# A change to a kernel

A Trainium2 kernel in Tile. Each change is traced through the code before it is run; then its result is given, and at the end why.

## The inputs

From the reference program:

~~~python
D_MODEL = 2048
BATCH = 1
SEQ = 256
DEPTH = 1
GRID_W = 64
CTX_LEN = 256
EPS = 1e-6
ATT_HEADS = 16
ATT_KV_HEADS = 4
ATT_GROUP = ATT_HEADS // ATT_KV_HEADS
ATT_HEAD_DIM = 128
ATT_WIDTH = ATT_HEADS * ATT_HEAD_DIM
ATT_KV_WIDTH = ATT_KV_HEADS * ATT_HEAD_DIM
WINDOW = 128
Q_BLOCK = 128
ROPE_BASE = 10000.0
HG_HEADS = 16
HG_EXPAND = 128
HG_HEAD_V = 128
HG_FDIM = HG_HEADS * HG_EXPAND
HG_VDIM = HG_HEADS * HG_HEAD_V
CHUNK = 64
LB_REST_INIT = 1.5
N_BRANCH = 2
OFF_ATT_Q = 0
OFF_ATT_K = OFF_ATT_Q + ATT_WIDTH
OFF_ATT_V = OFF_ATT_K + ATT_KV_WIDTH
OFF_ATT_G = OFF_ATT_V + ATT_KV_WIDTH
OFF_HG_Q = OFF_ATT_G + ATT_WIDTH
OFF_HG_FF = OFF_HG_Q + HG_FDIM
OFF_HG_FB = OFF_HG_FF + HG_FDIM
OFF_HG_I = OFF_HG_FB + HG_FDIM
OFF_HG_G = OFF_HG_I + HG_VDIM
OFF_MERGE = OFF_HG_G + HG_VDIM
IN_COLS = OFF_MERGE + N_BRANCH * D_MODEL
kernel_name = 'hybrid_hgrn2_swa_sink_block'
_drawn_inputs = setup_inputs
def setup_inputs(seed: int = 0) -> dict:
    key = jax.random.key(seed)
    ks = jax.random.split(key, 17)
    f32 = jnp.float32
    nrm = lambda k, shape: jax.random.normal(k, shape, dtype=f32)
    return {
        'x': nrm(ks[0], (BATCH, SEQ, D_MODEL)),
        'c': nrm(ks[1], (BATCH, D_MODEL)),
        'ctx': nrm(ks[2], (BATCH, CTX_LEN, D_MODEL)),
        'c_ctx': nrm(ks[3], (D_MODEL,)),
        'w_ada': nrm(ks[4], (DEPTH, D_MODEL, 3 * D_MODEL)) * (0.5 * D_MODEL ** -0.5),
        'b_ada': nrm(ks[5], (DEPTH, 3 * D_MODEL)) * 0.02,
        'norm_gain': 1.0 + 0.02 * nrm(ks[6], (DEPTH, D_MODEL)),
        'w_in': nrm(ks[7], (DEPTH, D_MODEL, IN_COLS)) * D_MODEL ** -0.5,
        'b_merge': nrm(ks[8], (DEPTH, N_BRANCH, D_MODEL)) * 0.02,
        'lb_logits_fwd': (0.1 * nrm(ks[9], (DEPTH + 1, HG_FDIM))).at[-1].add(LB_REST_INIT),
        'lb_logits_bwd': (0.1 * nrm(ks[10], (DEPTH + 1, HG_FDIM))).at[-1].add(LB_REST_INIT),
        'hgrn_norm_gain': 1.0 + 0.02 * nrm(ks[11], (DEPTH, HG_VDIM)),
        'w_o_hgrn': nrm(ks[12], (DEPTH, HG_VDIM, D_MODEL)) * HG_VDIM ** -0.5,
        'sink_logits': nrm(ks[13], (DEPTH, ATT_HEADS)) * 0.5,
        'w_o_attn': nrm(ks[14], (DEPTH, ATT_WIDTH, D_MODEL)) * ATT_WIDTH ** -0.5,
        'w_out': nrm(ks[15], (DEPTH, D_MODEL, D_MODEL)) * D_MODEL ** -0.5,
        'final_norm_gain': 1.0 + 0.02 * nrm(ks[16], (D_MODEL,)),
    }
def setup_inputs(seed=0):
    import zlib
    import numpy as np
    out = dict(_drawn_inputs(seed))
    spreads = {}
    factors = {'ctx': 6.502,
     'c_ctx': 3.121,
     'b_ada': 5.965,
     'norm_gain': 8.0,
     'b_merge': 21.596,
     'lb_logits_fwd': 2.936,
     'lb_logits_bwd': 2.984,
     'hgrn_norm_gain': 39.943,
     'sink_logits': 8.0,
     'final_norm_gain': 8.418}
    for name, (base, spread) in spreads.items():
        noise = np.random.default_rng([zlib.crc32(name.encode()), seed]).standard_normal(out[name].shape)
        drawn = base * np.exp(spread * noise) if base else spread * noise
        out[name] = jnp.asarray(drawn.astype(out[name].dtype))
    for name, factor in factors.items():
        out[name] = (out[name] * factor).astype(out[name].dtype)
    return out
~~~

## The kernel

This version passes the check below. Parts that the changes do not touch are left out, as marked.

~~~python
from contextlib import ExitStack
import concourse.bass as bass
import concourse.tile as tile
from concourse import mybir
from concourse._compat import with_exitstack
F32 = mybir.dt.float32
F32R = mybir.dt.float32r
U8 = mybir.dt.uint8
AF = mybir.ActivationFunctionType
ALU = mybir.AluOpType
PSUM = bass.MemoryType.PSUM
P = 128
D = 2048
T = 256
KT = D // P
HD = 128
EPS = 1e-6
NEG = -3.0e38
PRIO = 100000
C_Q, C_K, C_V, C_G = 0, 2048, 2560, 3072
C_HQ, C_FF, C_FB, C_HI, C_HG = 5120, 7168, 9216, 11264, 13312
C_MA, C_MB = 15360, 17408
K_ID = 0
K_COS = 128
K_SIN = K_COS + 2 * HD
K_TRI = K_SIN + 2 * HD
K_END = K_TRI + 2 * P
LEVELS = (1, 2, 4, 8, 16, 32, 64)
@with_exitstack
def block_kernel(ctx: ExitStack, tc: tile.TileContext, x, c, cx, c_ctx, w_ada, b_ada, norm_gain, w_in,
                 b_merge, lb_f, lb_b, hg_gain, w_oh, sink, w_oa, w_out, fin_gain, cst, msk, out):
    nc = tc.nc
    pe, act, dve, pool = nc.tensor, nc.scalar, nc.vector, nc.gpsimd
    def pl(name, bufs=1, **kw):
        return tc.tile_pool(name=name, bufs=bufs, **kw)
    few = ctx.enter_context(pl("few", side="right"))
    fp = ctx.enter_context(pl("fp", side="right"))
    pad = ctx.enter_context(pl("pad"))
    base = ctx.enter_context(pl("base"))
    wp = ctx.enter_context(pl("wp"))
    pj = ctx.enter_context(pl("pj", 4, space=PSUM))
    ps = ctx.enter_context(pl("ps", 1, space=PSUM))
    def row_bcast(src, n):
        return bass.AP(src.tensor, src.offset, [[0, P], [1, n]])
    def wload(w, row0, nk, col0, ncol, rp=None):
        raw = (rp or wp).tile([P, 1024], F32, tag="raw", name="raw", bufs=8 if rp else 4)
        rv = raw[:, : len(col0) * nk * ncol].rearrange("p (g k c) -> p g k c", g=len(col0), k=nk)
        for g, co in enumerate(col0):
            nc.sync.dma_start(rv[:, g], w[row0: row0 + nk * P, co: co + ncol].rearrange("(k p) c -> p k c", p=P))
        return raw, rv
    def wchunk(w, row0, nk, col0, ncol):
        cl = col0 if isinstance(col0, tuple) else (col0,)
        raw, rv = wload(w, row0, nk, cl, ncol)
        h = wp.tile([P, 1024], F32R, tag="wh", name="wh", bufs=3)
        lo = wp.tile([P, 1024], F32R, tag="wl", name="wl", bufs=3)
        n = len(cl) * nk * ncol
        with tc.high_priority(PRIO):
            act.activation(h[:, :n], raw[:, :n], AF.Copy)
            dve.tensor_tensor(lo[:, :n], raw[:, :n], h[:, :n].bitcast(F32), op=ALU.subtract)
        parts = [(h[:, g * nk * ncol: (g + 1) * nk * ncol].rearrange("p (k c) -> p k c", k=nk),
                  lo[:, g * nk * ncol: (g + 1) * nk * ncol].rearrange("p (k c) -> p k c", k=nk)) for g in range(len(cl))]
        return parts if isinstance(col0, tuple) else parts[0]
    def mm3(o, s, m, first, last):
        pe.matmul(o, s[0], m[0], start=first, stop=False)
        pe.matmul(o, s[0], m[1], start=False, stop=False)
        pe.matmul(o, s[1], m[0], start=False, stop=last)
    def bank(name="pj"):
        return pj.tile([P, 512], F32, tag="pj", name=name)
    def proj_tok_g(w, col0, src, toks):
        banks = [bank() for _ in toks]
        for k0 in range(0, KT, 2):
            h, lo = wchunk(w, k0 * P, 2, col0, 512)
            for i, t in enumerate(toks):
                for j in range(2):
                    mm3(banks[i], src(k0 + j, t), (h[:, j, :], lo[:, j, :]), k0 + j == 0, k0 + j == KT - 1)
            yield len(toks) * 6 * 512
        return banks
    def result(g):
        while True:
            try:
                next(g)
            except StopIteration as e:
                return e.value
    def proj_tok(*a):
        return result(proj_tok_g(*a))
    def proj_col_chunk(banks, ch, k0, ntok, nk=4, j0=0):
        h, lo = ch
        for i in range(2):
            cs = slice(i * P, (i + 1) * P)
            for j in range(j0, j0 + nk):
                kt = k0 + j
                mm3(banks[i][:, :ntok], (h[:, j, cs], lo[:, j, cs]), (xH[:, kt, :ntok], xL[:, kt, :ntok]),
                    kt == 0, kt == KT - 1)
    def proj_col_g(w, col0, ntok):
        banks = [bank() for _ in range(2)]
        for k0 in range(0, KT, 4):
            proj_col_chunk(banks, wchunk(w, k0 * P, 4, col0, 256), k0, ntok)
            yield 24 * ntok
        return banks
    cs = few.tile([P, K_END], F32, name="cs")
    ident = cs[:, K_ID: K_ID + P]
    mk = pad.tile([P, 8, P], U8, name="mk")
    mhalf = pad.tile([P, 8], F32, name="mhalf")
    pool.memset(mhalf, -0.5)
    xH = base.tile([P, KT, 512], F32R, tag="xH", name="xH")
    xL = base.tile([P, KT, 512], F32R, tag="xL", name="xL")
    cols = pad.tile([P, P], F32, name="cols")
    lbc = pad.tile([P, 4, 16], F32, name="lbc")
    turn = [0]
    def alt():
        turn[0] ^= 1
        return f"al{turn[0] + 1}"
    def rstd_of(ss, n, rs):
        w = ss.shape[1]
        pool.tensor_scalar(rs, ss, 1.0 / n, EPS, op0=ALU.mult, op1=ALU.add)
        pool.tensor_tensor(rs, rs, mhalf[:, :w], op=ALU.pow)
    def x_st(kt, t):
        sl = slice(t * P, (t + 1) * P)
        return xH[:, kt, sl], xL[:, kt, sl]
    def contract(lhs, load, w, rp):
        pa = ps.tile([P, 512], F32, tag="al1", name="pa")
        n = w // P
        for k0 in range(0, KT, 4):
            mv = []
            for g in range(4):
                if g == len(mv):
                    mv += load(k0 + g)
                pe.matmul(pa[32 * g: 32 * g + 32, :w], lhs[:, k0 + g, :], mv[g], start=k0 == 0, stop=k0 == KT - 4,
                          tile_position=(0, 32 * g))
            yield
        part = base.tile([P, 512], F32, tag="bb", name="part", bufs=2)
        with tc.high_priority(2 * PRIO):
            act.activation(part[:, :w], pa[:, :w], AF.Copy)
        yield
        tq = ps.tile([P, 512], F32, tag="tp", name="tq")
        for q in range(n):
            pe.transpose(tq[:, q * P: (q + 1) * P], part[:, q * P: (q + 1) * P], ident)
        red = rp.tile([P, 4, 2], F32, tag="red", name="red", bufs=2)
        with tc.high_priority(2 * PRIO):
            dve.tensor_reduce(red[:, :n], tq[:, :w].rearrange("p (q g r) -> p q r g", q=n, g=4)[:, :, 0:2, :],
                              mybir.AxisListType.X, ALU.add)
        return red[:, :n]
    def gate_chunk(acc, g, k0):
        wr = wload(w_ada, k0 * P, 2, (4096 + 512 * g,), 512)[1][:, 0]
        for j in range(2):
            cc = cg[:, k0 + j: k0 + j + 1]
            if k0 + j == 0:
                dve.tensor_scalar(acc, wr[:, j, :], cc, None, op0=ALU.mult)
            else:
                dve.scalar_tensor_tensor(acc, wr[:, j, :], cc, acc, op0=ALU.mult, op1=ALU.add)
    def gate_end(acc, g):
        tq = ps.tile([P, 512], F32, tag="tp", name="tqg")
        for q in range(4):
            pe.transpose(tq[:, q * P: (q + 1) * P], acc[:, q * P: (q + 1) * P], ident)
        red = pad.tile([P, 4], F32, tag="redg", name="redg")
        dve.tensor_reduce(red, tq.rearrange("p (q k) -> p q k", q=4), mybir.AxisListType.X, ALU.add)
        gv = gcol[:, 4 * g: 4 * g + 4]
        dve.tensor_tensor(gv, red, gv, op=ALU.add)
    cg = pad.tile([P, KT], F32, name="cg")
    gcol = few.tile([P, KT], F32, name="gcol")
    biasF = few.tile([P, 6, 2], F32, name="biasF")
    raw_f = [fp.tile([P, 2, 512], F32, tag=tg, name="rawf", bufs=nb) for tg, nb in (("F0", 2), ("F1", 1), ("F0", 2))]
    with pl("st", reuse_waits="tile") as st:
        cT = st.tile([P, KT, 32], F32, name="cT")
        shT = st.tile([P, KT, 32], F32, name="shT")
        X = st.tile([P, 4, D], F32, name="X")
        rows = st.tile([48, P], F32, name="rows")
        rows2 = st.tile([80, P], F32, name="rows2")
        crow = st.tile([48, P], F32, name="crow")
        rv = lambda a: a.rearrange("(r p) -> r p", p=P)
        with tc.high_priority(3 * PRIO):
# ... lines 172 to 175 left out
            csig = st.tile([32, P], F32, name="csig")
            act.activation(csig, crow[:32], AF.Sigmoid)
            dve.tensor_tensor(crow[:32], csig, crow[:32], op=ALU.mult)
            tp = ps.tile([P, 512], F32, tag="tp", name="tp")
            pe.transpose(tp[:, :48], crow, ident[:48, :48])
            dve.tensor_copy(gcol, tp[:, 32:48])
            dve.tensor_copy(cg, tp[:, 0:16])
# ... lines 183 to 190 left out
        tp = ps.tile([P, 512], F32, tag="tp", name="tp")
# ... lines 192 to 194 left out
        ssx = st.tile([P, 4], F32, name="ssx")
        ssy = st.tile([P, 4, 4], F32, name="ssy")
        rsx = st.tile([P, 4], F32, name="rsx")
        def turn_x(i):
            for n in range(4):
                junk = base.tile([P, 512], F32, tag="sm", name="junk", bufs=3)
# ... lines 201 to 223 left out
        scl = st.tile([P, KT, 2], F32, name="scl")
        def modulation(s, k, n):
            w = n * P
            def load(kt):
                return [m[0] for m in columns(w_ada, kt, 1024 // w, (s * D + k * P,), w)]
            red = yield from contract(cT, load, w, st)
            bcol = cols[:, 16 * s + k: 16 * s + k + n].unsqueeze(2).to_broadcast([P, n, 2])
            with tc.high_priority(2 * PRIO):
                if s == 0:
                    dve.tensor_tensor(shT[:, k: k + n, 0:2], red, bcol, op=ALU.add)
                else:
# ... lines 235 to 237 left out
                    dve.tensor_tensor(mv, mv, ngc, op=ALU.mult)
        def columns(w, kt, nk, col0, ncol):
            rv_ = wload(w, kt * P, nk, col0, ncol, st)[1]
            return [[rv_[:, g, j, :] for g in range(len(col0))] for j in range(nk)]
        def halves(t):
            return [t[:, i * T: (i + 1) * T].rearrange("p (a t) -> p a t", a=2) for i in range(2)]
        def scaled(kt):
            with tc.high_priority(2 * PRIO):
                for i, (h, lo) in enumerate(zip(halves(xH[:, kt, :]), halves(xL[:, kt, :]))):
                    xv_ = X[:, 2 * i: 2 * i + 2, kt * P: (kt + 1) * P]
                    sc = scl[:, kt, i: i + 1]
                    act.activation(h, xv_, AF.Copy, scale=sc)
                    dve.scalar_tensor_tensor(lo, xv_, sc, h.bitcast(F32), op0=ALU.mult, op1=ALU.subtract)
        def shifted(kt):
            xm = base.tile([P, 512], F32, tag="sm", name="xm", bufs=3)
            with tc.high_priority(2 * PRIO):
                for i, m in enumerate(halves(xm)):
                    xv_ = X[:, 2 * i: 2 * i + 2, kt * P: (kt + 1) * P]
                    dve.tensor_scalar(m, xv_, scl[:, kt, i: i + 1], shT[:, kt, i: i + 1], op0=ALU.mult, op1=ALU.add)
                act.activation(xH[:, kt, :], xm, AF.Copy)
                dve.tensor_tensor(xL[:, kt, :], xm, xH[:, kt, :].bitcast(F32), op=ALU.subtract)
        def bounds():
            tb = ps.tile([P, 512], F32, tag="tp", name="tp")
# ... lines 261 to 263 left out
            lm = st.tile([P, 2, 16], F32, name="lm")
            le = st.tile([P, 2, 2, 16], F32, name="le")
# ... lines 266 to 273 left out
        def first_pieces(first, kts):
            for kt in kts:
                if kt % 2 == 0:
                    chs["p"] = wchunk(w_in, kt * P, 2, (C_FF, C_FB), 256)
                if kt % 4 == 0:
                    chs["q"] = wchunk(w_in, kt * P, 4, C_FF + 256, 256)
                proj_col_chunk(first[0], chs["p"][0], kt - kt % 2, 512, 1, kt % 2)
                yield
                proj_col_chunk(first[1], chs["p"][1], kt - kt % 2, 512, 1, kt % 2)
                yield
                proj_col_chunk(first[2], chs["q"], kt - kt % 4, 512, 1, kt % 4)
                yield
        def shift_bias(cols0, w, q0):
            nk = 1024 // (w * len(cols0))
            def load(kt):
                rv_ = wload(w_in, kt * P, nk, cols0, w, st)[1]
                return [rv_[:, :, j, :] if len(cols0) > 1 else rv_[:, 0, j, :] for j in range(nk)]
            n = w * len(cols0) // P
            red = yield from contract(shT, load, w * len(cols0), st)
            dve.tensor_copy(biasF[:, q0: q0 + n, :], red)
        def take(g, n):
            for _ in range(n):
                next(g, None)
        def then(*gs):
            for g in gs:
                yield from g
                yield
        UNITS = ((0, 2), (2, 4), (6, 4), (10, 4), (14, 2))
        chs = {}
        with tc.manual_schedule(engines={mybir.EngineType.PE, mybir.EngineType.SP}):
# ... lines 304 to 309 left out
            first = [(bank(), bank()), (bank(), bank()),
                     tuple(ps.tile([P, 512], F32, tag=tg, name="pf") for tg in ("o", "al2"))]
# ... lines 312 to 331 left out
            for b3, dst in zip(first, raw_f):
                for i in range(2):
                    if i:
                        dve.tensor_copy(dst[:, i, :], b3[i])
                    else:
                        act.activation(dst[:, i, :], b3[i], AF.Copy)
            last = modulation(0, 12, 4)
            add = then(shift_bias((C_FF, C_FB), 256, 0), shift_bias((C_FF + 256,), 256, 4))
            hi = proj_tok_g(w_in, C_HI, x_st, range(4))
            for k0, (g_, steps) in zip(range(0, KT, 2), ((last, 4), (last, 1), (last, 9), (add, 0), (add, 4), (add, 1),
                                                         (add, 5), (add, 1))):
                next(hi)
                take(g_, steps)
                if k0 == 4:
                    for kt in range(12, KT):
                        shifted(kt)
            bv0 = result(hi)
            take(add, 99)
            nc.sync.dma_start(cs[:, P:], cst[:, P:])
        mkf = wp.tile([P, 1024], F32, tag="raw", name="mkf", bufs=4)
# ... lines 352 to 354 left out
    def bias_row(row, n, late=None):
        bb = base.tile([P, 512], F32, tag="bb", name="bb", bufs=2)
        if late is not None:
            pool.tensor_copy(bb[:, 0:1], late)
        nc.gpsimd.dma_start(bb, row_bcast(b_merge[row: row + 1, n * 512: (n + 1) * 512], 512))
        return bb
    hp = ctx.enter_context(pl("hg", reuse_waits="tile"))
    bH = hp.tile([P, KT, T], F32R, name="bH")
    bL = hp.tile([P, KT, T], F32R, name="bL")
    zero = few.tile([P, 1], F32, name="zero")
    pool.memset(zero, 0.0)
    zeros = zero.to_broadcast([P, T])
    def forget(banks, d, h0, F, bias=None):
        for i in range(2):
            sg = base.tile([P, 512], F32, tag="sm", name="sg", bufs=3)
            if bias is None:
                act.activation(sg, banks[i], AF.Sigmoid)
            else:
                for r in range(2):
                    ts = slice(r * T, (r + 1) * T)
                    act.activation(sg[:, ts], F[:, i, ts], AF.Sigmoid, bias=biasF[:, bias + i, r: r + 1])
            dve.tensor_scalar(F[:, i, :], sg, lbc[:, 2 + d, h0 + i: h0 + i + 1],
                              lbc[:, d, h0 + i: h0 + i + 1], op0=ALU.mult, op1=ALU.add)
    def pair(g, p, grp, F, banks_q):
        h0 = 4 * g + 2 * p
        v, vc, _ = grp
        A = hp.tile([P, 4, 512], F32, tag="A", name="A")
        X2 = hp.tile([P, 2048], F32, tag="X2", name="X2")
        E = X2[:, :1024].rearrange("p (d h t) -> p d h t", d=2, h=2)
        qk = hp.tile([P, 2, 512], F32, tag="qk", name="qk")
        qT, ksum = qk[:, 0, :], qk[:, 1, :]
        Kmt = hp.tile([P, 2, 512], F32, tag="Km", name="Kmt")
        def v3(ap):
            return ap.rearrange("p (h t) -> p h t", h=2)
        for i in range(2):
            pool.memset(E[:, 0, i, T - 1: T], 1.0)
            pool.memset(E[:, 1, i, 0:1], 1.0)
            fa = F[0][:, i, T + 1: 512]
            ea = E[:, 0, i, 0: T - 1]
            rev = lambda a: bass.AP(a.tensor, a.offset + T - 2, [list(a.ap[0]), [-1, T - 1]])
            dve.tensor_tensor_scan(rev(ea), rev(fa), zeros[:, : T - 1], 1.0, ALU.mult, ALU.add)
            dve.tensor_tensor_scan(E[:, 1, i, 1:T], F[1][:, i, T: 511], zeros[:, : T - 1], 1.0, ALU.mult, ALU.add)
        for d in range(2):
            dve.scalar_tensor_tensor(E[:, d], F[d][:, :, T:512], -1.0, E[:, d], op0=ALU.add, op1=ALU.mult)
        for d in range(2):
            act.activation(v3(A[:, 3 * d, :]), F[d][:, :, 0:T], AF.Identity, scale=-1.0, bias=1.0)
        for i in range(2):
            sg = base.tile([P, 512], F32, tag="sm", name="sgq", bufs=3)
            act.activation(sg[:, :T], banks_q[i][:, :T], AF.Sigmoid)
            dve.tensor_tensor(qT[:, i * T: (i + 1) * T], banks_q[i][:, :T], sg[:, :T], op=ALU.mult)
        dve.tensor_tensor(v3(A[:, 2, :]), v3(qT), F[0][:, :, 0:T], op=ALU.mult)
        dve.tensor_tensor(v3(A[:, 1, :]), v3(qT), F[1][:, :, 0:T], op=ALU.mult)
        dve.tensor_tensor(ksum, A[:, 0, :], A[:, 3, :], op=ALU.add)
        Af = A.rearrange("p a t -> p (a t)")
        pst = list(Af.ap[0])
        def mix(a0, da, t0, nt, b):
            return bass.AP(Af.tensor, Af.offset + a0 * 512 + t0,
                           [pst, [2 * b, nt // (2 * b)], [da * 512 + b, 2], [1, b]])
        kslot = {1: Kmt[:, 0], 2: Kmt[:, 1], 4: qk[:, 0], 8: Kmt[:, 0], 16: Kmt[:, 1], 32: qk[:, 0], 64: Kmt[:, 0]}
        qslot = {2: accT[:, 1], 4: qk[:, 1], 16: accT[:, 1], 32: qk[:, 1]}
        def copies(b):
            dst = lambda a: a.rearrange("p (n two b) -> p n two b", two=2, b=b)
            act.activation(dst(kslot[b]), mix(0, 3, 0, 512, b), AF.Copy)
            if b in qslot:
                act.activation(dst(qslot[b]), mix(1, 1, 0, 512, b), AF.Copy)
        def level(al, z, b):
            for a in range(4):
                for c in range(2):
                    s0 = a * P + 64 * c
                    t0 = s0 if b < 64 else a * P + 64 * (1 - c)
                    o = al[64 * c: 64 * c + 64, z * 256 + a * 64: z * 256 + a * 64 + 64]
                    if b == 0:
                        ky, mv = ksum[:, s0: s0 + 64], qT[:, s0: s0 + 64]
                    elif b in qslot:
                        ky, mv = kslot[b][:, s0: s0 + 64], qslot[b][:, t0: t0 + 64]
                    else:
                        ky = kslot[b][:, s0: s0 + 64]
                        mv = A[:, 2 - c, t0: t0 + 64]
                        if b < 64:
                            o = o.rearrange("p (n two b) -> p n two b", two=2, b=b)
                            mv = mix(1, 1, t0, 64, b)
                    pe.matmul(o, ky, mv, start=True, stop=True, tile_position=(0, 64 * c))
        def keep(al, z, b):
            for c in range(2):
                hf = slice(64 * c, 64 * c + 64)
                tf = hf if b < 64 else slice(64 * (1 - c), 64 * (1 - c) + 64)
                src = al[hf, z * 256: z * 256 + 256].rearrange("p (a b) -> p a b", a=4)
                if b in (0, 64):
                    act.activation(AT[hf, 0:4, tf], src, AF.Copy)
                else:
                    m = mk[hf, LEVELS.index(b), tf].unsqueeze(1).to_broadcast([64, 4, 64])
                    dve.copy_predicated(AT[hf, 0:4, tf], m, src)
        tots = {}
        def grow(b):
            n2 = 512 // (2 * b)
            if b == 1:
                even = [F[d][:, :, 0:T].rearrange("p h (n two) -> p h n two", two=2)[:, :, :, 0] for d in range(2)]
                odd = [F[d][:, :, 0:T].rearrange("p h (n two) -> p h n two", two=2)[:, :, :, 1] for d in range(2)]
            else:
                tv = tots[b].rearrange("p d (n two) -> p d n two", two=2)
                even, odd = tv[:, :, :, 0], tv[:, :, :, 1]
            toff = 1024 - 2 * 512 // b
            Tn = TT[:, toff: toff + 2 * n2].rearrange("p (d n) -> p d n", d=2)
            if b == 1:
                for d in range(2):
                    for a, par, f in ((d, 0, odd[d]), (2 + d, 1, even[d])):
                        av = v3(A[:, a, :]).rearrange("p h (n two) -> p h n two", two=2)[:, :, :, par]
                        dve.tensor_tensor(av, av, f, op=ALU.mult)
                    dve.tensor_tensor(v3(Tn[:, d, :]), even[d], odd[d], op=ALU.mult)
            else:
                for a0, par, f in ((0, 0, odd), (2, 1, even)):
                    av = A[:, a0: a0 + 2, :].rearrange("p a (n two b) -> p a n two b", two=2, b=b)[:, :, :, par, :]
                    if b == 128 and a0 == 0:
                        dve.tensor_tensor(av[:, 1], av[:, 1], f[:, 1].unsqueeze(2).to_broadcast([P, n2, b]),
                                          op=ALU.mult)
                    elif b == 128:
                        dve.tensor_tensor(av[:, 0], av[:, 0], f[:, 0].unsqueeze(2).to_broadcast([P, n2, b]),
                                          op=ALU.mult)
                    else:
                        dve.tensor_tensor(av, av, f.unsqueeze(3).to_broadcast([P, 2, n2, b]), op=ALU.mult)
                if b < 128:
                    dve.tensor_tensor(Tn, even, odd, op=ALU.mult)
            tots[2 * b] = Tn
        AT = X2[:, :1024].rearrange("p (a t) -> p a t", a=8)
        TT = X2[:, 1024:]
        def al_bank():
            return ps.tile([P, 512], F32, tag=alt(), name="al")
# ... lines 482 to 488 left out
        for d in range(2):
            tw = ps.tile([P, 512], F32, tag=alt(), name="tw")
            for i in range(2):
                for s in range(2):
                    pe.transpose(tw[:, (2 * i + s) * P: (2 * i + s + 1) * P], E[:, d, i, s * P: (s + 1) * P], ident)
            act.activation(wT[:, 4 * d: 4 * d + 4, :], tw.rearrange("p (a b) -> p a b", a=4), AF.Copy)
        yield 1.0
        so = hp.tile([P, 2, 512], F32, tag="so", name="so")
        S = so[:, 0, :].rearrange("p (d h v) -> p d h v", d=2, h=2)
        sb = ps.tile([P, 512], F32, tag=alt(), name="sb")
        for d in range(2):
            for i in range(2):
                o = sb[:, (2 * d + i) * HD: (2 * d + i + 1) * HD]
                for s in range(2):
                    pe.matmul(o, wT[:, 4 * d + 2 * i + s, :], vc[:, s, (2 * p + i) * HD: (2 * p + i + 1) * HD],
                              start=s == 0, stop=s == 1)
        act.activation(so[:, 0, :], sb, AF.Copy, scale=-1.0)
        a1 = al_bank()
        level(a1, 0, 0)
        level(a1, 1, 1)
        yield 1.0
        yield 1.0
        grow(1)
        for b in (2, 4):
            copies(b)
            grow(b)
        copies(8)
        keep(a1, 0, 0)
        keep(a1, 1, 1)
        yield 2.5
        a2, a3 = al_bank(), al_bank()
        level(a2, 0, 2)
        level(a2, 1, 4)
        level(a3, 0, 8)
        for b in (8, 16, 32):
            grow(b)
            copies(2 * b)
# ... lines 526 to 538 left out
        al = ps.tile([P, 512], F32, tag="o", name="al")
        for i in range(2):
            t0, t1 = slice(i * T, i * T + P), slice(i * T + P, (i + 1) * T)
            pe.matmul(al[:, 2 * i * P: (2 * i + 1) * P], A[:, 0, t0], A[:, 2, t1], start=True, stop=True)
            pe.matmul(al[:, (2 * i + 1) * P: (2 * i + 2) * P], A[:, 3, t1], A[:, 1, t0], start=True, stop=True)
        act.activation(AT[:, 4:8, :], al.rearrange("p (a b) -> p a b", a=4), AF.Copy)
        grow(128)
        yield 1.5
        ob = ps.tile([P, 2, 2, HD], F32, tag="o", name="ob")
        for t in range(2):
            tq = slice(t * P, (t + 1) * P)
            for i in range(2):
                o = ob[:, t, i, :]
                hv = slice((2 * p + i) * HD, (2 * p + i + 1) * HD)
                ht = slice(i * T + t * P, i * T + (t + 1) * P)
                pe.matmul(o, AT[:, 2 * i + t, :], v[:, t, hv], start=True, stop=False)
                pe.matmul(o, AT[:, 4 + 2 * i + (1 - t), :], v[:, 1 - t, hv], start=False, stop=False)
                pe.matmul(o, A[:, 2, ht], S[:, 0, i, :], start=False, stop=False)
                pe.matmul(o, A[:, 1, ht], S[:, 1, i, :], start=False, stop=True)
        srs = few.tile([P, 8], F32, tag="ss", name="ss", bufs=2)
        ss, rs = srs[:, :4], srs[:, 4:]
        ot = so[:, 1, :].rearrange("p (t h v) -> p t h v", t=2, h=2)
        for t in range(2):
            for i in range(2):
                act.activation(ot[:, t, i, :], ob[:, t, i, :], AF.Square, accum_out=ss[:, 2 * t + i: 2 * t + i + 1])
        rstd_of(ss, HD, rs)
        for t in range(2):
            for i in range(2):
                dve.scalar_tensor_tensor(ot[:, t, i, :], ob[:, t, i, :], rs[:, 2 * t + i: 2 * t + i + 1],
                                         grp[2][:, t, (2 * p + i) * HD: (2 * p + i + 1) * HD],
                                         op0=ALU.mult, op1=ALU.mult)
        def turned():
            to = ps.tile([P, 2, 2, HD], F32, tag="tp", name="to")
            for i in range(2):
                for t in range(2):
                    pe.transpose(to[:, i, t, :], ot[:, t, i, :], ident)
            for i in range(2):
                h = h0 + i
                gc = cols[:, 112 + h: 113 + h]
                tv = to[:, i].rearrange("p t v -> p (t v)")
                act.activation(bH[:, h, :], tv, AF.Copy, scale=gc)
                dve.scalar_tensor_tensor(bL[:, h, :], tv, gc, bH[:, h, :].bitcast(F32), op0=ALU.mult, op1=ALU.subtract)
        done[:] = [turned]
    done = []
    def run(g):
        for _ in g:
            pass
    STEP = 24 * 512
    def weave(g, filler):
        ahead = 0
        for want in g:
            ahead -= want * STEP
            while ahead < 0:
                got = next(filler, None)
                if got is None:
                    break
                ahead += got
        run(filler)
    def alternate(g, filler, n):
        for _ in g:
            for _ in range(n):
                next(filler, None)
        run(filler)
    def token_values(bv, grp):
        v = hp.tile([P, 2, 512], F32, tag="v", name="v")
        vc = hp.tile([P, 2, 512], F32, tag="vc", name="vc")
        for t in range(4):
            to_, from_ = (v if t < 2 else vc)[:, t % 2, :], bv[t]
            if t % 2:
                dve.tensor_copy(to_, from_)
            else:
                act.activation(to_, from_, AF.Copy)
        grp[:2] = [v, vc]
    def output_gate(bg, grp):
        grp[2] = hp.tile([P, 2, 512], F32, tag="gate", name="gate")
        for t in range(2):
            sg = base.tile([P, 512], F32, tag="sm", name="sgg", bufs=3)
            act.activation(sg, bg[t], AF.Sigmoid)
            dve.tensor_tensor(grp[2][:, t, :], bg[t], sg, op=ALU.mult)
    def gates():
        for g in range(4):
            for k0 in range(0, KT, 2):
                gate_chunk(accT[:, 0, :], g, k0)
                yield
            gate_end(accT[:, 0, :], g)
        while True:
            yield
    def inputs(n, grp, res):
        g, p = divmod(n, 2)
        h0 = 2 * n
        if n == 1:
            output_gate((yield from proj_tok_g(w_in, C_HG, x_st, range(2))), grp)
        F = [raw_f[2] if h0 == 2 and d == 0 else
             fp.tile([P, 2, 512], F32, tag=f"F{d}", name=f"F{d}", bufs=2 - d) for d in range(2)]
        if h0 > 2:
            forget((yield from proj_col_g(w_in, C_FF + h0 * HD, 512)), 0, h0, F[0])
        forget((yield from proj_col_g(w_in, C_FB + h0 * HD, 512)), 1, h0, F[1])
        if p == 0:
            bv = yield from proj_tok_g(w_in, C_HI + 512 * g, x_st, range(4))
            token_values(bv, grp)
            output_gate((yield from proj_tok_g(w_in, C_HG + 512 * g, x_st, range(2))), grp)
        res[:] = [F, (yield from proj_col_g(w_in, C_HQ + h0 * HD, T))]
    def with_gates(filler):
        for got in filler:
            count[0] += got
            if count[0] >= 3 * STEP:
                count[0] -= 3 * STEP
                next(gate)
            yield got
    def merge_inputs():
        for n in range(3):
            bm = yield from proj_tok_g(w_in, C_MA + n * 512, x_st, range(2))
            y[n] = fp.tile([P, 2, 512], F32, tag="F0" if n < 2 else "F1", name="y", bufs=2 if n < 2 else 1)
            merge_gate(bm, n, 0, y[n])
    y = [None] * 4
    def merge_gate(bm, n, row, dst):
        bb = biases.pop((row, n), None)
        if bb is None:
            bb = bias_row(row, n)
        for t in range(2):
            dve.tensor_tensor(dst[:, t, :], bm[t], bb, op=ALU.add)
            act.activation(dst[:, t, :], dst[:, t, :], AF.Sigmoid)
    with tc.manual_schedule(engines={mybir.EngineType.PE}):
        accT = fp.tile([P, 2, 512], F32, tag="acc", name="acc")
        gate, count = gates(), [0]
        grps = [[None] * 3 for _ in range(4)]
        token_values(bv0, grps[0])
        res = [raw_f[:2], None]
        forget(None, 0, 0, raw_f[0], 0)
        forget(None, 1, 0, raw_f[1], 2)
        forget(None, 0, 2, raw_f[2], 4)
        res[1] = result(proj_col_g(w_in, C_HQ, T))
        for n in range(8):
            if n == 7:
                for m in range(2):
                    biases[0, m] = bias_row(0, m, res[0][0][:, 0, 0:1])
            nxt = [None] * 2
            weave(pair(n // 2, n % 2, grps[n // 2], *res),
                  with_gates(inputs(n + 1, grps[(n + 1) // 2], nxt) if n < 7 else merge_inputs()))
            res = nxt
        for f in done:
            f()
        for _ in range(33):
            next(gate)
    def b_st(kt, t):
        sl = slice(t * P, (t + 1) * P)
        return bH[:, kt, sl], bL[:, kt, sl]
    def part_a(n):
        by = proj_tok(w_oh, n * 512, b_st, range(2))
        for t in range(2):
            dve.tensor_tensor(y[n][:, t, :], by[t], y[n][:, t, :], op=ALU.mult)
    part_a(0)
    bm = proj_tok(w_in, C_MA + 3 * 512, x_st, range(2))
    y[3] = hp.tile([P, 2, 512], F32, tag="vc", name="y")
    merge_gate(bm, 3, 0, y[3])
    for n in range(1, 4):
        part_a(n)
    XH, XL = xH[:, :, T:], xL[:, :, T:]
    def k_mov(j):
        return XH[:, 2 * j: 2 * j + 2, :], XL[:, 2 * j: 2 * j + 2, :]
    def v_st(kt, j):
        r, co = 8 + 2 * kt + j // 2, (j % 2) * HD
        return XH[:, r, co: co + HD], XL[:, r, co: co + HD]
    def split(dh, dl, src, **kw):
        act.activation(dh, src, AF.Copy, **kw)
        dve.tensor_tensor(dl, src, dh.bitcast(F32), op=ALU.subtract)
    sgb = {}
    Q_TAGS = (("v", "qk"), ("gate", "so"))
    G_TAGS = ((hp, "Km"), (fp, "acc"))
    def gt_tile(j, shape, name):
        po, tg = G_TAGS[j % 2]
        return po.tile(shape, F32, tag=tg, name=name)
    at = hp
    with tc.manual_schedule(engines={mybir.EngineType.PE}):
        sk = few.tile([P, 16], F32, name="sk")
        nc.gpsimd.dma_start(sk, row_bcast(sink, 16))
        def rope(dst, src, t):
            cos = cs[:, K_COS + t * HD: K_COS + (t + 1) * HD].unsqueeze(1).to_broadcast([P, 4, HD])
            dve.tensor_tensor(dst, src.rearrange("p (h d) -> p h d", h=4), cos, op=ALU.mult)
            tmp = base.tile([P, 4, 2, 2, 32], F32, tag="bb", name="rt", bufs=2)
            sv = src.rearrange("p (h a s d) -> p h a s d", h=4, a=2, s=2)
            sn = cs[:, K_SIN + t * HD: K_SIN + (t + 1) * HD].rearrange("p (a s d) -> p a s d", a=2, s=2)
            for s in range(2):
                dve.tensor_tensor(tmp[:, :, :, s, :], sv[:, :, :, 1 - s, :],
                                  sn[:, :, s, :].unsqueeze(1).to_broadcast([P, 4, 2, 32]), op=ALU.mult)
            tf = tmp.rearrange("p h a s d -> p h (a s d)")
            dve.tensor_tensor(dst, dst, tf, op=ALU.add)
        bk = proj_tok(w_in, C_K, x_st, range(4))
        kr = at.tile([P, 4, 4, HD], F32, tag="A", name="kr")
        for t in range(4):
            if t < 2:
                rope(kr[:, t], bk[t], t)
            else:
                act.activation(kr[:, t], bk[t].rearrange("p (h d) -> p h d", h=4), AF.Copy)
        bv = proj_tok(w_in, C_V, x_st, range(4))
        for t in range(4):
            rows = slice(8 + 2 * t, 10 + 2 * t)
            split(XH[:, rows, :], XL[:, rows, :], bv[t].rearrange("p (r c) -> p r c", r=2))
        def keys():
            for t in range(4):
                tk = ps.tile([P, 512], F32, tag="tp", name="tkk")
                for j in range(4):
                    pe.transpose(tk[:, j * P: (j + 1) * P], kr[:, t, j, :], ident)
                dst = [X[:, t // 2: 8: 2, (t % 2) * P: (t % 2 + 1) * P] for X in (XH, XL)]
                split(dst[0], dst[1], tk.rearrange("p (j t) -> p j t", j=4))
                yield
        def group_in(j, st):
            bq = yield from proj_tok_g(w_in, C_Q + 512 * j, x_st, range(2))
            def turn_q(t):
                qr = base.tile([P, 4, HD], F32, tag="bb", name="qr", bufs=2)
                rope(qr, bq[t], t)
                yield
                tk = ps.tile([P, 512], F32, tag="tp", name="tkq")
                for i in range(4):
                    pe.transpose(tk[:, i * P: (i + 1) * P], qr[:, i, :], ident)
                qh, ql = [X[:, t].rearrange("p h t -> p (h t)") for X in st["q"]]
                act.activation(qh, tk, AF.Copy, scale=HD ** -0.5)
                dve.scalar_tensor_tensor(ql, tk, HD ** -0.5, qh.bitcast(F32), op0=ALU.mult, op1=ALU.subtract)
            turning = [turn_q(t) for t in range(2)]
            next(turning[0])
            st["q"] = [at.tile([P, 2, 4, P], F32R, tag=tg, name="qTa") for tg in Q_TAGS[j % 2]]
            st["g"] = gt_tile(j, [P, 4, T], "ga")
            for hf in range(2):
                bg = [bank() for _ in range(2)]
                for k0 in range(0, KT, 4):
                    proj_col_chunk(bg, wchunk(w_in, k0 * P, 4, C_G + 512 * j + 256 * hf, 256), k0, T)
                    yield
                    if (hf, k0) == (0, 4):
                        next(turning[0], None)
                    if (hf, k0) == (0, 0):
                        next(turning[1])
                    if (hf, k0) == (0, 12):
                        next(turning[1], None)
                for i in range(2):
                    sg = base.tile([P, 512], F32, tag="bb", name="sga", bufs=2)
                    act.activation(sg[:, :T], bg[i][:, :T], AF.Sigmoid)
                    dve.tensor_tensor(st["g"][:, 2 * hf + i, :], bg[i][:, :T], sg[:, :T], op=ALU.mult)
        def attend(sts):
            prs, pTs = {}, {}
            def scores(n):
                j, t, i = n // 8, n // 4 % 2, n % 4
                h = 4 * j + i
                sc = ps.tile([P, 512], F32, tag=alt(), name="sc")
                mm3(sc.rearrange("p (a k) -> p a k", a=2), [X[:, t, i, :] for X in sts[j]["q"]], k_mov(j), True, True)
                mt = sc[:, (1 - t) * P: (2 - t) * P]
                tri = cs[:, K_TRI + t * P: K_TRI + (t + 1) * P]
                mx = few.tile([P, 4], F32, tag="mx", name="mx", bufs=4)
                dve.tensor_tensor(mt, mt, tri, op=ALU.add)
                dve.tensor_reduce(mx[:, 0:1], sc, mybir.AxisListType.X, ALU.max)
                dve.tensor_scalar(mx[:, 1:2], mx[:, 0:1], sk[:, h: h + 1], -1.0, op0=ALU.max, op1=ALU.mult)
                pr = base.tile([P, 512], F32, tag="sm", name="pr", bufs=3)
                act.activation(pr, sc, AF.Exp, bias=mx[:, 1:2], accum_out=mx[:, 2:3])
                act.activation(mx[:, 3:4], sk[:, h: h + 1], AF.Exp, bias=mx[:, 1:2])
                dve.tensor_tensor(mx[:, 2:3], mx[:, 2:3], mx[:, 3:4], op=ALU.add)
                dve.reciprocal(mx[:, 2:3], mx[:, 2:3])
                act.activation(pr, pr, AF.Copy, scale=mx[:, 2:3])
                prs[n] = pr
            def turned(n):
                i = n % 4
                if i == 0:
                    pTs[n // 4] = [at.tile([P, 4, 4, P], F32R, tag=tg, name="pT") for tg in ("A", "X2")]
                pT = pTs[n // 4]
                tk = ps.tile([P, 4, P], F32, tag="tp", name="tkp")
                for q in range(4):
                    pe.transpose(tk[:, q, :], prs[n][:, q * P: (q + 1) * P], ident)
                split(pT[0][:, :, i, :], pT[1][:, :, i, :], tk)
            def values(m):
                j, t = m // 2, m % 2
                pT = pTs[m]
                ob = ps.tile([P, 512], F32, tag="o", name="oba")
                for kt in range(4):
                    mm3(ob, v_st(kt, j), [X[:, kt].rearrange("p h t -> p (h t)") for X in pT], kt == 0, kt == 3)
                br = base.tile([P, 4, P], F32, tag="bb", name="br", bufs=2)
                dve.tensor_tensor(br, ob.rearrange("p (h t) -> p h t", h=4), sts[j]["g"][:, :, t * P: (t + 1) * P],
                                  op=ALU.mult)
                hs = slice(4 * j, 4 * j + 4)
                split(bH[:, hs, t * P: (t + 1) * P], bL[:, hs, t * P: (t + 1) * P], br)
            for n in range(35):
                if n < 32:
                    with tc.high_priority(2 * PRIO):
                        scores(n)
                yield
                with tc.high_priority(2 * PRIO):
                    if n % 4 == 2 and n > 2:
                        values(n // 4 - 1)
                    if 2 <= n < 34:
                        turned(n - 2)
                yield
        def gates_b(n):
            sgb[n] = yield from proj_tok_g(w_in, C_MB + n * 512, x_st, range(2))
        def fill(sts):
            for j in range(1, 4):
                yield from group_in(j, sts[j])
            yield from gates_b(0)
            sg0 = gt_tile(0, [P, 2, 512], "sgb")
            merge_gate(sgb[0], 0, 1, sg0)
            sgb[0] = sg0
            yield from gates_b(1)
        sts = [{} for _ in range(4)]
        alternate(keys(), group_in(0, sts[0]), 2)
        alternate(attend(sts), fill(sts), 1)
    xv = [at.tile([P, D], F32, tag=tg, name="xv") for tg in ("A", "X2")]
    fg = [at.tile([P, 1024], F32, tag=tg, name="fg") for tg in Q_TAGS[0]]
    gt = [at.tile([P, 1024], F32, tag=tg, name="gt") for tg in Q_TAGS[1]]
# ... lines 843 to 845 left out
    def part_b(n):
        by = proj_tok(w_oa, n * 512, b_st, range(2))
        for t in range(2):
            yt = base.tile([P, 512], F32, tag="sm", name="yt", bufs=3)
            dve.tensor_tensor(yt, by[t], sgb[n][:, t, :], op=ALU.mult)
            dve.tensor_tensor(y[n][:, t, :], y[n][:, t, :], yt, op=ALU.add)
            tk = ps.tile([P, 4, P], F32, tag="tp", name="tky")
            for i in range(4):
                pe.transpose(tk[:, i, :], y[n][:, t, i * P: (i + 1) * P], ident)
            ks = slice(4 * n, 4 * n + 4)
            split(XH[:, ks, t * P: (t + 1) * P], XL[:, ks, t * P: (t + 1) * P], tk)
# ... lines 857 to 864 left out
    def y_st(kt, t):
        sl = slice(t * P, (t + 1) * P)
        return XH[:, kt, sl], XL[:, kt, sl]
    ones = base.tile([P, 512], F32, tag="sm", name="ones", bufs=3)[:, :P]
    pool.memset(ones, 1.0)
    for n in range(4):
        pg = ps.tile([P, 512], F32, tag="o", name="pg")
        dg = base.tile([P, 4, P], F32, tag="bb", name="dgm", bufs=2)
# ... lines 873 to 876 left out
    fin = few.tile([P, 14], F32, name="fin")
    ssf = fin[:, :10].rearrange("p (t n) -> p t n", t=2)
    rsf = fin[:, 10:12]
    def settle(t, bo, c0, width, slot, gain=True):
        cl = slice(c0, c0 + width)
        ch = slice(c0 % 1024, c0 % 1024 + width)
        ht = base.tile([P, 512], F32, tag="bb", name="ht", bufs=2)[:, :width]
        dve.tensor_tensor(ht, bo, gt[c0 // 1024][:, ch], op=ALU.mult)
        dve.tensor_tensor(xv[t][:, cl], xv[t][:, cl], ht, op=ALU.add)
        sq = base.tile([P, 512], F32, tag="sm", name="fsq", bufs=3)[:, :width]
        act.activation(sq, xv[t][:, cl], AF.Square, accum_out=ssf[:, t, slot: slot + 1])
        if gain:
            dve.tensor_tensor(xv[t][:, cl], xv[t][:, cl], fg[c0 // 1024][:, ch], op=ALU.mult)
# ... lines 890 to 894 left out
    for k0 in range(0, KT, 4):
        h, lo = wchunk(w_out, k0 * P, 4, D - 512, 256)
# ... lines 897 to 899 left out
    for k0 in range(0, KT, 4):
        raw, _ = wload(w_out, k0 * P, 4, (D - 256,), 256)
# ... lines 902 to 908 left out
        be = bank()
        for kt in range(KT):
# ... lines 911 to 948 left out
def kernel(**inputs):
# ... lines 950 to 964 left out
    for name, v in ins.items():
        v = np.ascontiguousarray(v)
        arrays[f"in_{name}_dram"] = v
        args.append(nc.dram_tensor(f"in_{name}_dram", v.shape, mybir.dt.from_np(v.dtype), kind="ExternalInput").ap())
    args.append(nc.dram_tensor("out_0_dram", (T, D), F32, kind="ExternalOutput").ap())
# ... lines 970 to 974 left out
~~~

## The check

Each version is built for the chip and then run in the instruction-level simulator with its race detector on. The run must end, and the outputs must be finite and agree with the reference within bounds. A version can fail by a data race, a semaphore race, a deadlock, NaN or inf, wrong values, a read of memory that it has not written, or a refusal by the build. The simulator fills memory that was never written with NaN and refuses most reads of bytes that still belong to an earlier tile. Tile gives a tile its slot at its first write; tiles of one tag take their slots in the order in which the code first writes them, while other ready work may be reordered; a deadlock over slots is found when the kernel is built. The race detector takes semaphore waits and drains, with what follows from them, as order. Queue order serves between TensorE's matmuls and transposes, except in the row-tile case below; on another engine it does not order a compute instruction's write after an earlier compute instruction's read, whatever the distance. It also counts as data races, when nothing orders them, two engines on one PSUM bank and 32-partition quadrant, reads included; two matmuls from different row tiles of one tiling mode into one bank and quadrant; and two Pool instructions in which different Q7 cores both read or both write the same 16 partitions, the cores being counted from each operand's start partition. A wait on an engine's compute instruction covers its earlier compute instructions. Most reads of SBUF or PSUM bytes last written under another tensor's name are refused, padding included.

## Change 1, to the kernel above

~~~diff
--- before.py
+++ after.py
@@ -91,19 +91,42 @@
                 kt = k0 + j
                 mm3(banks[i][:, :ntok], (h[:, j, cs], lo[:, j, cs]), (xH[:, kt, :ntok], xL[:, kt, :ntok]),
                     kt == 0, kt == KT - 1)
-    def proj_col_g(w, col0, ntok):
+    def proj_col_g(w, col0):
         banks = [bank() for _ in range(2)]
         for k0 in range(0, KT, 4):
-            proj_col_chunk(banks, wchunk(w, k0 * P, 4, col0, 256), k0, ntok)
-            yield 24 * ntok
+            proj_col_chunk(banks, wchunk(w, k0 * P, 4, col0, 256), k0, 512)
+            yield 24 * 512
         return banks
+    def proj_col_x_g(w, col0):
+        banks = [bank() for _ in range(2)]
+        for k0 in range(0, KT, 4):
+            h, lo = wchunk(w, k0 * P, 4, col0, 256)
+            for i in range(2):
+                cs_ = slice(i * P, (i + 1) * P)
+                for j in range(4):
+                    kt = k0 + j
+                    def both():
+                        pe.matmul(banks[i].rearrange("p (a t) -> p a t", a=2), h[:, j, cs_], xHL[:, :, kt, :T],
+                                  start=kt == 0, stop=kt == KT - 1)
+                    if kt == 0:
+                        both()
+                    pe.matmul(banks[i][:, :T], lo[:, j, cs_], xH[:, kt, :T], start=False, stop=False)
+                    if kt:
+                        both()
+            yield 24 * T
+        return banks
+    def halves_sum(bank_, tag, bufs):
+        o = base.tile([P, 512], F32, tag=tag, name="hsum", bufs=bufs)
+        act.activation(o[:, :T], bank_[:, T:], AF.Copy)
+        dve.tensor_tensor(o[:, :T], bank_[:, :T], o[:, :T], op=ALU.add)
+        return o[:, :T]
     cs = few.tile([P, K_END], F32, name="cs")
     ident = cs[:, K_ID: K_ID + P]
     mk = pad.tile([P, 8, P], U8, name="mk")
     mhalf = pad.tile([P, 8], F32, name="mhalf")
     pool.memset(mhalf, -0.5)
-    xH = base.tile([P, KT, 512], F32R, tag="xH", name="xH")
-    xL = base.tile([P, KT, 512], F32R, tag="xL", name="xL")
+    xHL = base.tile([P, 2, KT, 512], F32R, tag="xHL", name="xHL")
+    xH, xL = xHL[:, 0], xHL[:, 1]
     cols = pad.tile([P, P], F32, name="cols")
     lbc = pad.tile([P, 4, 16], F32, name="lbc")
     turn = [0]
@@ -399,9 +422,10 @@
         for d in range(2):
             act.activation(v3(A[:, 3 * d, :]), F[d][:, :, 0:T], AF.Identity, scale=-1.0, bias=1.0)
         for i in range(2):
-            sg = base.tile([P, 512], F32, tag="sm", name="sgq", bufs=3)
-            act.activation(sg[:, :T], banks_q[i][:, :T], AF.Sigmoid)
-            dve.tensor_tensor(qT[:, i * T: (i + 1) * T], banks_q[i][:, :T], sg[:, :T], op=ALU.mult)
+            qs = halves_sum(banks_q[i], "sm", 3)
+            qi = qT[:, i * T: (i + 1) * T]
+            act.activation(qi, qs, AF.Sigmoid)
+            dve.tensor_tensor(qi, qi, qs, op=ALU.mult)
         dve.tensor_tensor(v3(A[:, 2, :]), v3(qT), F[0][:, :, 0:T], op=ALU.mult)
         dve.tensor_tensor(v3(A[:, 1, :]), v3(qT), F[1][:, :, 0:T], op=ALU.mult)
         dve.tensor_tensor(ksum, A[:, 0, :], A[:, 3, :], op=ALU.add)
@@ -506,8 +530,6 @@
         a1 = al_bank()
         level(a1, 0, 0)
         level(a1, 1, 1)
-        yield 1.0
-        yield 1.0
         grow(1)
         for b in (2, 4):
             copies(b)
@@ -631,13 +653,13 @@
         F = [raw_f[2] if h0 == 2 and d == 0 else
              fp.tile([P, 2, 512], F32, tag=f"F{d}", name=f"F{d}", bufs=2 - d) for d in range(2)]
         if h0 > 2:
-            forget((yield from proj_col_g(w_in, C_FF + h0 * HD, 512)), 0, h0, F[0])
-        forget((yield from proj_col_g(w_in, C_FB + h0 * HD, 512)), 1, h0, F[1])
+            forget((yield from proj_col_g(w_in, C_FF + h0 * HD)), 0, h0, F[0])
+        forget((yield from proj_col_g(w_in, C_FB + h0 * HD)), 1, h0, F[1])
         if p == 0:
             bv = yield from proj_tok_g(w_in, C_HI + 512 * g, x_st, range(4))
             token_values(bv, grp)
             output_gate((yield from proj_tok_g(w_in, C_HG + 512 * g, x_st, range(2))), grp)
-        res[:] = [F, (yield from proj_col_g(w_in, C_HQ + h0 * HD, T))]
+        res[:] = [F, (yield from proj_col_x_g(w_in, C_HQ + h0 * HD))]
     def with_gates(filler):
         for got in filler:
             count[0] += got
@@ -667,7 +689,7 @@
         forget(None, 0, 0, raw_f[0], 0)
         forget(None, 1, 0, raw_f[1], 2)
         forget(None, 0, 2, raw_f[2], 4)
-        res[1] = result(proj_col_g(w_in, C_HQ, T))
+        res[1] = result(proj_col_x_g(w_in, C_HQ))
         for n in range(8):
             if n == 7:
                 for m in range(2):
@@ -759,9 +781,9 @@
             st["q"] = [at.tile([P, 2, 4, P], F32R, tag=tg, name="qTa") for tg in Q_TAGS[j % 2]]
             st["g"] = gt_tile(j, [P, 4, T], "ga")
             for hf in range(2):
-                bg = [bank() for _ in range(2)]
+                bg = proj_col_x_g(w_in, C_G + 512 * j + 256 * hf)
                 for k0 in range(0, KT, 4):
-                    proj_col_chunk(bg, wchunk(w_in, k0 * P, 4, C_G + 512 * j + 256 * hf, 256), k0, T)
+                    next(bg)
                     yield
                     if (hf, k0) == (0, 4):
                         next(turning[0], None)
@@ -769,10 +791,11 @@
                         next(turning[1])
                     if (hf, k0) == (0, 12):
                         next(turning[1], None)
-                for i in range(2):
-                    sg = base.tile([P, 512], F32, tag="bb", name="sga", bufs=2)
-                    act.activation(sg[:, :T], bg[i][:, :T], AF.Sigmoid)
-                    dve.tensor_tensor(st["g"][:, 2 * hf + i, :], bg[i][:, :T], sg[:, :T], op=ALU.mult)
+                for i, b in enumerate(result(bg)):
+                    gs = halves_sum(b, "bb", 2)
+                    gi = st["g"][:, 2 * hf + i, :]
+                    act.activation(gi, gs, AF.Sigmoid)
+                    dve.tensor_tensor(gi, gi, gs, op=ALU.mult)
         def attend(sts):
             prs, pTs = {}, {}
             def scores(n):
~~~

### Trace

**Step 1. The hunks.**
- H1: `proj_col_g` loses `ntok` and is fixed at 512. New `proj_col_x_g` uses two `pj` banks (4 slots) and `wchunk` tags raw/wh/wl. New `halves_sum` uses tags `sm` or `bb`. `xH` and `xL` become views of one tile `xHL` [128, 2, 16, 512] F32R.
- H2: in `pair`, the query reads its bank through `halves_sum`, and the sigmoid lands in `qT`.
- H3: two `yield 1.0` after `level(a1, 1, 1)` are removed; this touches `weave`, `v`, `vc`, `gate`, `F1` and `al1/al2`.
- H4, H5: call sites in `inputs` and before the loop.
- H6, H7: the attention gate uses `proj_col_x_g` and `halves_sum(b, "bb", 2)`.

**Step 2. Flags in `proj_col_x_g`.** Does a `start` wipe a partial sum?
- kt=0: `both()` with start writes all 512 columns, h·xH in 0..255 and h·xL in 256..511. Then lo·xH adds onto 0..255.
- kt=7: lo adds first, then `both()` adds.
- kt=15: lo adds, then `both()` carries `stop`.

The Trainium skill, "PSUM — Partial Sum Buffer", states that a first matmul clears the written bits over the whole bank and sets them where it writes, and that later matmuls add where bits are set. `if kt == 0: both()` is the only start per bank and covers every column. The two halves sum to the three products of `mm3`. The output is 512 fp32, one bank.

**Step 3. The operand `xHL[:, :, kt, :T]`.** The pattern is partition, [8192, 2], [1, 256]. A row holds 16384 elements, so the step stays inside the partition and under 32768. Space is 64 KiB against 2×32 KiB before. `scaled` and `shifted` write through the views, so the bytes carry the name `xHL`. Columns `:T` are disjoint from `XH, XL = xH[:, :, T:], xL[:, :, T:]`, which attention overwrites.

**Step 4. `halves_sum`.** ScalarE copies `bank_[:, T:]` into `o[:, :T]`. VectorE then reads `bank_[:, :T]` and `o`: one PSUM input, one SBUF input. Can both engines touch the bank together? The VectorE add reads the `o` that ScalarE wrote, so its wait follows the ScalarE bank read. The sigmoid writes `qi`; the multiply reads `qi` and `qs` after it. Only the written half `o[:, :T]` is returned. Each `sm` or `bb` tile replaces one allocation of the same tag at the same place, and its readers wait on no TensorE work.

**Step 5. Attention.** Four `next(bg)` calls run the four chunks, and `result(bg)` takes the return value. The banks are created at the first `next`, in the same position relative to `bq`. With hf=0, `bq` holds two slots and `bg` two. `bq[0]` and `bq[1]` are released by the two `rope` calls, issued before and at (0,0). The four slots suffice.

**Step 6. The removed yields in `weave`.** Units are STEP = 12288. Filler sizes:
- FF: 4×1 and FB: 4×1.
- HI: 8×1, since 4·6·512 = 12288.
- HG: 8×0.5 and HQ: 4×0.5.

The printed yields of `pair` were 1, 1, 1, 2.5, hidden ones (526–538), 1.5, which is 7+H. They are now 5+H. Lines 482–488 and 526–538 are left out, and H is not guessed.

`ob` follows `yield 1.5`, with no yield after it. So the filler demanded before `ob` drops from about 7+H to 5+H units, and the rest runs in `run(filler)`.

**Step 7. Single-slot tags.** `v`, `vc` and `gate` have one slot each. For odd n, the filler `inputs(n+1)` has p=0 and writes a new `v` after FF+FB+HI = 16 units. The old `v` is read by `ob`'s matmuls. Must `ob` precede that write in the fixed TensorE order? The `bv` banks take all four `pj` slots, and the HG matmuls wait for `token_values` to drain them. If those came before `ob`, TensorE would wait on itself. Before the change `ob` came at 7+H; now it comes 2 units earlier, farther from 16.

For n=0, `inputs(1)` writes `grp[2]` after 4 units, when the ninth `next` resumes past the last chunk. The pair reads `grp[2]` after its last yield. Demand is 5+H, at least 5. After eight steps of 0.5 the supply is 4, below 5, so the ninth call runs `output_gate`. `grp[2]` is set before the read.

**Step 8. `F1` and `done`.** `F1` has one slot. The new `F1` is written after 8 units, and the old one is last read in `grow(1)`, which now comes after 1 unit plus hidden early yields instead of 3. `F0` has two slots.

`done[:] = [turned]` is presumably called inside the next pair, in unseen lines. It sits in pair code, so its order against `so` (one slot, read as `ot` by `turned`) is unchanged: deleting yields does not reorder pair lines.

**Step 9. `tp`, `accT` and the gate stream.** `with_gates` steps `gate` every 3 units of filler. `gate_chunk` works on `accT[:, 0, :]` and the pair uses `accT[:, 1]`, so they are disjoint. `gate_end` takes `tp`, transposes, and reduces at once. Total filler is unchanged, so the number of gate steps is unchanged and only their position among pair lines shifts.

Is there a cycle through `raw` (4 slots)? `gate_chunk`'s raw tile is released by VectorE operations that wait on no TensorE work. In `gate_end` the transposes wait only on VectorE accumulation, and VectorE is not order-fixed here: `engines={PE}`.

**Step 10. `al1/al2`.** `a1` is written by `level`, then read by `keep(a1, ...)` before `yield 2.5`. `a2, a3` follow and one takes `a1`'s tag. Its release depends on `keep`, which depends on `level(a1)`, earlier on TensorE. With the yields gone, no filler sits between; `grow` rewrites `A` and `copies` overwrites `qk` and `Kmt` after the `level` reads, and these are tracked accesses. `keep` for b=0 on ScalarE and b=1 on VectorE share the bank, with lines unchanged, and both write `AT[hf, 0:4, tf]`, which orders them per half.

**Step 11. `pj` at pair start.** `banks_q` hold two slots while the next FF takes the other two. FB can take the slots of `banks_q`, which the two `halves_sum` calls release at the head of the pair. For n=7, `bias_row` holds both `bb` slots until `merge_gate` for n=0,1 at 4 and 8 units. The pair's `halves_sum` uses `sm`, so it does not compete. The third `bias_row` waits for the first release, whose matmuls precede it.

**Step 12. Forecast.** No fault was found in the printed lines. The arithmetic matches `mm3`, and the removed yields move pair work earlier against the single-slot writes. The riskiest new access is the narrow lo matmul without start into a shared bank, closed by `if kt == 0: both()`. A residual risk lies in the unseen yields. A pass is expected.

Verdict before the run: it passes the check (chance of passing: 80 in 100).

### Result

The version passed the check. It also gave the right result on a Trainium2 chip.

## Why change 1 passed

A near version deadlocked:

~~~text
DeadlockException: Deadlock detected!
Tile sgq_7038 (needed by I-7039, InstActivation from kernel.py::427) is waiting for a slot of tag 'bb' of pool 'base' (bufs=2); all of that tag's slots are held by bb_7013, bb_7016.
Tile wh_7251 (needed by I-7253, InstActivation from kernel.py::58) is waiting for a slot of tag 'wh' (without tag= or offset=, a tile's tag is its name) of pool 'wp' (bufs=3); all of that tag's slots are held by wh_7176, wh_7194, wh_7233.
[cut]
~~~

From that version to this one:

~~~diff
--- before.py
+++ after.py
@@ -116,6 +116,6 @@
             yield 24 * T
         return banks
-    def halves_sum(bank_):
-        o = base.tile([P, 512], F32, tag="sm", name="hsum", bufs=3)
+    def halves_sum(bank_, tag, bufs):
+        o = base.tile([P, 512], F32, tag=tag, name="hsum", bufs=bufs)
         act.activation(o[:, :T], bank_[:, T:], AF.Copy)
         dve.tensor_tensor(o[:, :T], bank_[:, :T], o[:, :T], op=ALU.add)
@@ -423,8 +423,8 @@
             act.activation(v3(A[:, 3 * d, :]), F[d][:, :, 0:T], AF.Identity, scale=-1.0, bias=1.0)
         for i in range(2):
-            qs = halves_sum(banks_q[i])
-            sg = base.tile([P, 512], F32, tag="bb", name="sgq", bufs=2)
-            act.activation(sg[:, :T], qs, AF.Sigmoid)
-            dve.tensor_tensor(qT[:, i * T: (i + 1) * T], qs, sg[:, :T], op=ALU.mult)
+            qs = halves_sum(banks_q[i], "sm", 3)
+            qi = qT[:, i * T: (i + 1) * T]
+            act.activation(qi, qs, AF.Sigmoid)
+            dve.tensor_tensor(qi, qi, qs, op=ALU.mult)
         dve.tensor_tensor(v3(A[:, 2, :]), v3(qT), F[0][:, :, 0:T], op=ALU.mult)
         dve.tensor_tensor(v3(A[:, 1, :]), v3(qT), F[1][:, :, 0:T], op=ALU.mult)
@@ -531,5 +531,4 @@
         level(a1, 0, 0)
         level(a1, 1, 1)
-        yield 1.0
         grow(1)
         for b in (2, 4):
@@ -794,8 +793,8 @@
                         next(turning[1], None)
                 for i, b in enumerate(result(bg)):
-                    gs = halves_sum(b)
-                    sg = base.tile([P, 512], F32, tag="bb", name="sga", bufs=2)
-                    act.activation(sg[:, :T], gs, AF.Sigmoid)
-                    dve.tensor_tensor(st["g"][:, 2 * hf + i, :], gs, sg[:, :T], op=ALU.mult)
+                    gs = halves_sum(b, "bb", 2)
+                    gi = st["g"][:, 2 * hf + i, :]
+                    act.activation(gi, gs, AF.Sigmoid)
+                    dve.tensor_tensor(gi, gi, gs, op=ALU.mult)
         def attend(sts):
             prs, pTs = {}, {}
~~~

The tightest place is the head of the last `pair`. At `n == 7` the two `bias_row(0, m, ...)` calls take both slots of tag `bb` and keep them until `merge_gate` reads them. The first `merge_gate` needs the `C_MA` projection, 8 chunks of 6144, or 4 `STEP`.

TensorE order is fixed there by `manual_schedule`. Only one printed `yield 1.0` stands before `level(a1, 0, 0)`, which reads `qT` and `ksum`. A few lines before that yield are left out.

The near version allocated `sgq` with `tag="bb"`. The message names this: sgq_7038 waits while bb_7013 and bb_7016 hold both slots. The rest of the cycle follows from the code. `qT` needs `sgq`, `level` needs `qT`, and the matmuls that let `merge_gate` free `bb` stand behind `level`. The `wh` line is likely the consequence, weight chunks held by those stalled matmuls. The build found this deadlock, so no program existed.

The rule comes from the code and the message: with all of a tag's slots held, a slot cannot be requested by work that is needed by matmuls which precede, in the fixed TensorE order, the matmuls that free one. This version uses `halves_sum(banks_q[i], "sm", 3)` and `act.activation(qi, qs, AF.Sigmoid)`, so the query takes no `bb` tile.

The values rest on `if kt == 0: both()`, which covers all 512 columns and puts the single start on the bank's first matmul, where the Trainium skill, "PSUM — Partial Sum Buffer", requires it.

The trace in hindsight. Step 11 decided it: both `bb` slots are held at n=7, and the pair uses `sm`. Its "the next FF takes the other two" is false at n=0 and n=7, where the `C_HG` and `C_MA` projections take those two `pj` slots.

Step 4, "its readers wait on no TensorE work", is false. The sigmoid first writes `qk` or `st["g"]`, single slots that can wait on earlier matmuls.

Step 9, "operations that wait on no TensorE work", is false. The first `gate_chunk` of groups 1 to 3 overwrites `acc` after `gate_end`'s transposes. "wait only on VectorE accumulation" omits the one `tp` slot. All of these waits point to earlier TensorE work.

Steps 6 to 8 rested on left-out yields, and step 8 guessed where `done` is called. The pass settles that neither closes a slot cycle.

To carry over. When a change adds or retags a scratch tile inside a region with fixed TensorE order, list who holds that tag's slots at that point on every trip, special last trips included. Then check that the matmuls which free those slots come before the matmuls that need the new tile.
